# A change to a kernel

A Trainium2 kernel in raw Bass. Each change is traced through the code before it is run; then its result is given, and at the end why.

## The inputs

From the reference program:

~~~python
D_MODEL = 1024
BATCH = 1
SEQ = 512
DEPTH = 2
CHUNK = 64
HEAD_DIM = 64
A_HEADS = 8
A_LEFT_CHUNKS = 8
A_BAND = (A_LEFT_CHUNKS + 1) * CHUNK
REL_CLIP = 128
A_WIDTH = A_HEADS * HEAD_DIM
B_HEADS = 8
B_KV_HEADS = 2
B_WINDOW = 128
B_LEFT_CHUNKS = B_WINDOW // CHUNK - 1
B_BAND = (B_LEFT_CHUNKS + 1) * CHUNK
B_WIDTH = B_HEADS * HEAD_DIM
B_KV_WIDTH = B_KV_HEADS * HEAD_DIM
N_BRANCHES = 2
IN_COLS = 3 * A_WIDTH + B_WIDTH + 2 * B_KV_WIDTH + N_BRANCHES * D_MODEL
D_FF = 2816
N_EXPERTS = 8
TOP_K = 2
D_FF_EXPERT = 1408
N_DENSE = (DEPTH + 1) // 2
N_MOE = DEPTH // 2
EPS = 1e-6
NEG_INF = -1e30
kernel_name = "hybrid_chunk_relpos_swa_sink_moe"
_drawn_inputs = setup_inputs
def setup_inputs(seed: int = 0) -> dict:
    key = jax.random.key(seed)
    ks = jax.random.split(key, 20)
    def nrm(k, shape, scale):
        return jax.random.normal(k, shape, jnp.float32) * scale
    return {
        "x": nrm(ks[0], (BATCH, SEQ, D_MODEL), 1.0),
        "norm_mix": 1.0 + nrm(ks[1], (DEPTH, D_MODEL), 0.05),
        "w_in": nrm(ks[2], (DEPTH, D_MODEL, IN_COLS), D_MODEL ** -0.5),
        "b_gate": nrm(ks[3], (DEPTH, N_BRANCHES * D_MODEL), 0.1),
        "rel_bias": nrm(ks[4], (DEPTH, A_HEADS, 2 * REL_CLIP + 1), 0.1),
        "sinks": nrm(ks[5], (DEPTH, B_HEADS), 0.5),
        "w_branch_a": nrm(ks[6], (DEPTH, A_WIDTH, D_MODEL), A_WIDTH ** -0.5),
        "w_branch_b": nrm(ks[7], (DEPTH, B_WIDTH, D_MODEL), B_WIDTH ** -0.5),
        "w_out": nrm(ks[8], (DEPTH, D_MODEL, D_MODEL), D_MODEL ** -0.5),
        "norm_ffn": 1.0 + nrm(ks[9], (DEPTH, D_MODEL), 0.05),
        "ffn_w_gate": nrm(ks[10], (N_DENSE, D_MODEL, D_FF), D_MODEL ** -0.5),
        "ffn_w_up": nrm(ks[11], (N_DENSE, D_MODEL, D_FF), D_MODEL ** -0.5),
        "ffn_w_down": nrm(ks[12], (N_DENSE, D_FF, D_MODEL), D_FF ** -0.5),
        "w_router": nrm(ks[13], (N_MOE, D_MODEL, N_EXPERTS), D_MODEL ** -0.5),
        "moe_w_gate": nrm(ks[14], (N_MOE, N_EXPERTS, D_MODEL, D_FF_EXPERT), D_MODEL ** -0.5),
        "moe_w_up": nrm(ks[15], (N_MOE, N_EXPERTS, D_MODEL, D_FF_EXPERT), D_MODEL ** -0.5),
        "moe_w_down": nrm(ks[16], (N_MOE, N_EXPERTS, D_FF_EXPERT, D_MODEL), D_FF_EXPERT ** -0.5),
        "norm_final": 1.0 + nrm(ks[17], (D_MODEL,), 0.05),
    }
def setup_inputs(seed=0):
    import zlib
    import numpy as np
    out = dict(_drawn_inputs(seed))
    spreads = {}
    factors = {'b_gate': 3.989, 'rel_bias': 2.921, 'sinks': 3.804}
    for name, (base, spread) in spreads.items():
        noise = np.random.default_rng([zlib.crc32(name.encode()), seed]).standard_normal(out[name].shape)
        drawn = base * np.exp(spread * noise) if base else spread * noise
        out[name] = __import__('jax').numpy.asarray(drawn.astype(out[name].dtype))
    for name, factor in factors.items():
        out[name] = (out[name] * factor).astype(out[name].dtype)
    return out
~~~

## The kernel

This version passes the check below. Parts that the changes do not touch are left out, as marked.

~~~python
from contextlib import ExitStack
import concourse.bass as bass
from concourse import mybir
F32 = mybir.dt.float32
F32R = mybir.dt.float32r
BF16 = mybir.dt.bfloat16
U32 = mybir.dt.uint32
I32 = mybir.dt.int32
ALU = mybir.AluOpType
ACT = mybir.ActivationFunctionType
AX = mybir.AxisListType
P = 128
# ... lines 13 to 15 left out
KD = D // P
# ... lines 17 to 26 left out
UNIT = 8 * P
# ... lines 28 to 40 left out
FFN_START = N_MIX
# ... lines 42 to 44 left out
HALF_T = T // 2
# ... lines 46 to 63 left out
def build_kernel(nc, xT, g_mix, w_in, b_gate, rel_ext, sinks, w_a, w_b, w_out, g_ffn, w_gu, w_down, w_router,
                 moe_gu, moe_down, g_ffn_row, g_final_row, out):
    ctx = ExitStack()
    with ctx:
# ... lines 68 to 118 left out
        full = sb("full", [P, KF, 2, T], F32, gated_full)
# ... lines 120 to 126 left out
        def t_split(t, k2):
            if t == 3:
                return [a_both[:, KF - 2 + part, k2, :].rearrange("p (b c) -> p b c", c=HALF_T) for part in range(2)]
            at = [4 * t + 2 * part + k2 for part in range(2)]
# ... lines 131 to 133 left out
        def h_block(half, tokens):
            return full[:, 6 + 4 * half:10 + 4 * half, 0, tokens].rearrange("p (a b) c -> p a b c", b=2)
        def t_full(t):
            return full[:, 6 + 2 * t:8 + 2 * t, 1, :].rearrange("p a (b c) -> p a b c", c=HALF_T)
# ... lines 138 to 149 left out
        before = sb("before", [P, P], BF16, routed)
# ... lines 151 to 215 left out
        rms_ready, h_hi_ready, h_lo_ready = sem("rms_ready"), sem("h_hi_ready"), sem("h_lo_ready")
# ... lines 217 to 228 left out
        t_full_ready, t_hi_ready, t_lo_ready = sem("t_full_ready"), sem("t_hi_ready"), sem("t_lo_ready")
# ... lines 230 to 234 left out
        h32_ready = sem("h32_ready")
# ... lines 236 to 274 left out
        def down_turns(j, slots):
# ... lines 276 to 281 left out
            return [(sl, f, part) for sl, f, part in turns if sl < slots and f >= 0]
# ... lines 283 to 313 left out
        def x_part(part, sl):
            if sl == 0:
                return slice(P + part * P, 2 * P + part * P)
            return slice(3 * P, 3 * P + TAIL) if part else slice(P - TAIL, P)
# ... lines 318 to 384 left out
        def job_full(x):
            kind, f, j = JOBS[x]
            n, part = (FFN_START + 2 * f + j, slice(0, UNIT)) if kind == "unit" else seven_weights(f, j)
            return sums[part][:] if n is None else raw[:, n % RAW, part]
# ... lines 389 to 413 left out
        first_half, second_half = slice(0, HALF_T), slice(HALF_T, T)
# ... lines 415 to 550 left out
        def _(pool):
            pool.memset(idle[:], 0.0)
            pool.memset(eps[:], EPS).then_inc(basics, 1)
            pool.memset(ident[:], 0.0).then_inc(const_step, 1)
            pool.memset(ones[:], 1.0)
            pool.memset(mean_of[:], 1.0 / D).then_inc(basics, 1)
            pool.wait_ge(const_step, 1)
            pool.affine_select(out=ident[:], in_=ident[:], compare_op=ALU.not_equal, fill=1.0, base=0,
                               pattern=[[-1, P]], channel_multiplier=1).then_inc(basics, 1)
            pool.memset(bias_t[:, :, 0:2 * P], 0.0)
            pool.iota(alibi[:], [[-1, 2 * P]], base=P, channel_multiplier=1,
                      allow_small_or_imprecise_dtypes=True).then_inc(const_step, 1)
            pool.wait_ge(const_step, 2)
            pool.memset(alibi[HD:P, 0:2 * HD], -MASKED).then_inc(const_step, 1)
            pool.wait_ge(const_step, 3)
            pool.memset(alibi[0:HD, 0:HD], -MASKED).then_inc(const_step, 1)
            pool.wait_ge(const_step, 4)
            pool.memset(alibi[0:HD, 3 * HD:4 * HD], -MASKED).then_inc(const_step, 1)
            pool.wait_ge(const_step, 5)
            pool.sem_inc(consts, 1)
            def double_keys(layer):
                for u in K_UNITS:
                    pool.wait_ge(drained_dve, layer * N_PROJ + u + 1)
                    for own, hi, lo, other in halves(u):
                        pool.dma_start(hi[other, :], hi[own, :]).then_inc(k_doubled, 16)
                        pool.dma_start(lo[other, :], lo[own, :]).then_inc(k_doubled, 16)
            def after_step(layer, s):
                pool.wait_ge(probs_ready, layer * STEPS + min(s, STEPS - 1) + 1)
            def gate_lo(layer, g, half):
                n = MIX_START[layer] + U_GATE + g + 2
                c0, c1 = half * UNIT // 2, (half + 1) * UNIT // 2
                hi, lo = split_of(n, c0, c1)
                if half == 0:
                    pool.wait_ge(hi_ready, n + 1)
                    pool.wait_ge(lo_ready, n)
                ins = pool.tensor_tensor(lo, raw[:, n % RAW, c0:c1], hi.bitcast(F32), ALU.subtract)
                if half == 1:
                    ins.then_inc(lo_ready, 1)
                    pool.wait_ge(lo_ready, n + 1)
            def bias_rows(i):
                if i % HEADS:
                    pool.wait_ge(bias_ready, i // HEADS * 2 * HEADS + i % HEADS)
                else:
                    pool.wait_ge(rms_ready, 2 * (i // HEADS) + 1)
                pool.wait_ge(rel_copied[i // HEADS], 16)
                pool.dma_start(bias[:], bass.AP(tensor=rel_rows.tensor, offset=i * P * REL + P - 1, ap=[[REL - 1, P], [1, 2 * P]])
                               ).then_inc(bias_in, 16)
            def bias_mask(i):
                pool.wait_ge(bias_in, 16 * (i + 1))
                pool.memset(bias[0:HD, 3 * HD:4 * HD], MASKED).then_inc(bias_masked, 1)
                pool.wait_ge(bias_masked, i + 1)
            def distance_tile(layer, hh):
                H = layer * 2 * HEADS + hh
                head = step(TT * hh)["head"]
                if hh == HEADS:
                    pool.wait_ge(consts, 3)
                pool.wait_ge(nmax_ready, TT * (H - 1))
                pool.tensor_scalar(bias_t[:, H % 2, 2 * P:T], alibi[:], -2.0 ** -(head + 1), None, ALU.mult)
                pool.wait_ge(bias_ready, H)
                pool.tensor_copy(bias_t[:, H % 2, T:T + 1], sink[:, layer, head:head + 1]).then_inc(bias_ready, 1)
                pool.wait_ge(bias_ready, H + 1)
            def head_hi(layer, hh):
                H = layer * 2 * HEADS + hh
                r = step(4 * hh)["rows"]
                pool.wait_ge(y_added, H + 1)
                pool.tensor_copy(y_tiles(hh)[0][r:r + HD, :], y_sum[r:r + HD, :]).then_inc(y_hi_ready, 1)
                pool.wait_ge(y_hi_ready, H + 1)
            def head_lo(layer, hh):
                H = layer * 2 * HEADS + hh
                r = step(4 * hh)["rows"]
                y_hi, y_lo = y_tiles(hh)
                pool.tensor_tensor(y_lo[r:r + HD, :], y_sum[r:r + HD, :], y_hi[r:r + HD, :].bitcast(F32),
                                   ALU.subtract).then_inc(y_lo_ready, 1)
                pool.wait_ge(y_lo_ready, H + 1)
            def weight_sums(q, part):
                f = SEVENS[q]
                n = FFN_START + 2 * f
                gate, up = raw[:, n % RAW, :], raw[:, (n + 1) % RAW, :]
                split = lambda p, j: LOW_COUNT[JOB[("seven", SEVENS[p], j)]]
                if part == 0:
                    pool.wait_ge(raw_full[n % RAW], 16 * (n // RAW + 1))
                    pool.wait_ge(raw_full[(n + 1) % RAW], 16 * ((n + 1) // RAW + 1))
# ... lines 633 to 641 stand in the diff
                if part == 2:
                    pool.wait_ge(sums_ready, 4 * q + 2)
                    pool.wait_ge(seven_lo, split(q, 2))
                    pool.tensor_tensor(sums[2][:], gate[:, T:UNIT], sums[1][:], ALU.subtract).then_inc(sums_ready, 1)
            def low_on_pool(q):
                x = JOB[("seven", SEVENS[q], 5)]
                pool.wait_ge(seven_hi, x - 1)
                hi, lo = job_split(x)
                pool.tensor_tensor(lo, job_full(x), hi.bitcast(F32), ALU.subtract).then_inc(seven_lo_pool, 1)
            for layer in range(DEPTH):
                bias_rows(layer * HEADS)
                bias_mask(layer * HEADS)
                double_keys(layer)
                bias_rows(layer * HEADS + 1)
                bias_mask(layer * HEADS + 1)
                for hh in range(-2, 2 * HEADS - 1):
                    if hh >= -1:
                        after_step(layer, 4 * hh + 8)
                        gate_lo(layer, hh + 1, 0)
                        after_step(layer, 4 * hh + 9)
                        gate_lo(layer, hh + 1, 1)
                    if hh + 4 < HEADS:
                        bias_rows(layer * HEADS + hh + 4)
                    if hh >= 0:
                        after_step(layer, 4 * hh + 10)
                        head_hi(layer, hh)
                    if hh + 4 < HEADS:
                        bias_mask(layer * HEADS + hh + 4)
                    elif hh + 4 < 2 * HEADS:
                        distance_tile(layer, hh + 4)
                    if hh >= 0:
# ... lines 673 to 682 stand in the diff
                        if q % 2:
                            weight_sums(q, 0)
                            low_on_pool(q - 1)
                        else:
                            low_on_pool(q - 1)
                            weight_sums(q, 0)
                        weight_sums(q, 1)
                        weight_sums(q, 2)
                    low_on_pool(len(SEVENS) - 1)
            steps = [0]
            def one(ins):
                steps[0] += 1
                ins.then_inc(pool_step, 1)
                pool.wait_ge(pool_step, steps[0])
            pool.wait_ge(bias_masked, DEPTH * HEADS)
            pool.wait_ge(x_updated, 3 * KD)
            one(pool.memset(all_ones[:], 1.0))
            one(pool.memset(before[:], 1.0))
            one(pool.affine_select(out=before[:], in_=before[:], compare_op=ALU.is_gt, fill=0.0, base=0,
                                   pattern=[[1, P]], channel_multiplier=-1))
            one(pool.iota(rt[:, 0, :, :], [[0, TT], [-1, EXPERTS]], base=EXPERTS, channel_multiplier=0,
                          allow_small_or_imprecise_dtypes=True))
            one(pool.iota(rt[:, 1, :, :], [[0, TT], [SLOTS, EXPERTS]], base=0, channel_multiplier=0,
                          allow_small_or_imprecise_dtypes=True))
            for c in range(2):
                mine = slice(c * TT, (c + 1) * TT)
                one(pool.iota(entry[:, mine, 0], [[P, TT]], base=-PAD_H, channel_multiplier=1, allow_small_or_imprecise_dtypes=True))
                one(pool.iota(entry[:, mine, 1], [[2 * P, TT]], base=c - PAD_Y, channel_multiplier=2, allow_small_or_imprecise_dtypes=True))
            one(pool.iota(numbers[:], [[1, P]], base=0, channel_multiplier=0, allow_small_or_imprecise_dtypes=True))
            one(pool.iota(tile_base[:], [[-P, TT]], base=PAD_H, channel_multiplier=0, allow_small_or_imprecise_dtypes=True))
            pool.sem_inc(route_consts, 1)
            one(pool.memset(zeros[:], 0.0))
            pool.dma_start(h_dram[T:T + 1, :], zeros[:]).then_inc(zero_row_sent, 16)
            pool.wait_ge(rows_turned, TT)
            pool.memset(at_both[:].bitcast(F32), 0.0).then_inc(tail_clear, 1)
            pool.wait_ge(zero_row_sent, 16)
            pool.wait_ge(h_row_sent, 16 * TT)
            pool.wait_ge(lists_ready, 1)
            def where_used(p, sl, second_round, move):
                rows = (P, TAIL)[sl]
                if second_round or (p < N_SEC and sl == 0):
                    move(rows)
                    return
                used = (counts[0:1, p:p + 1], P) if p < N_SEC else (most[0:1, 0:1], CAP)
                with pool.If(pool.value_load(used[0], min_val=0, max_val=T) > used[1]):
                    move(rows)
                with pool.Else():
                    move(2)
            def gather(p, second_round=False):
                for sl in range(SLOTS):
                    def rows_in_slot(n):
                        pool.indirect_dma_start(
                            out=xg[0:n, sl, :], out_offset=None, in_=h_dram,
                            in_offset=bass.IndirectOffsetOnAxis(ap=lists[0:n, SLOTS * p + sl, 0:1], axis=0)).then_inc(xg_in[sl], 16)
                    if p == 0:
                        rows_in_slot((P, TAIL)[sl])
                    else:
                        where_used(p, sl, second_round, rows_in_slot)
            def sent_by(p):
                return 16 * (p if p <= LAST else p - 1)
            def next_rows(p, second_round):
                for sl in range(SLOTS):
                    pool.wait_ge(xg_in[sl], 16 * (p + 2))
                pool.wait_ge(xt_turned, 4 * (p + 2))
                gather(min(p + 2, N_SEC + MORE_SEC - 1), second_round=second_round)
            def moves(first, sections, to):
                for p in range(first, first + sections):
                    next_rows(p, first > 0)
                    for sl in range(SLOTS):
                        if p:
                            pool.wait_ge(y_sent[sl], sent_by(p))
                        pool.sem_inc(stage_free, 1)
                    for sl in range(SLOTS):
                        pool.wait_ge(y_copied, SLOTS * p + SLOTS + sl + 1)
                        where_used(p, sl, first > 0, lambda n: pool.indirect_dma_start(
                            out=to, out_offset=bass.IndirectOffsetOnAxis(ap=lists[0:n, SLOTS * p + sl, 1:2], axis=0),
                            in_=(x_rows if n == 2 else y_stage)[0:n, sl, :], in_offset=None, bounds_check=2 * T - 1, oob_is_err=False).then_inc(y_sent[sl], 16))
            gather(0)
            pool.wait_ge(xg_in[0], 16)
            pool.wait_ge(xg_in[1], 16)
# ... lines 763 to 788 left out
        def _(act_):
# ... lines 790 to 852 left out
            for layer in range(DEPTH):
# ... lines 854 to 939 left out
                for u in range(N_OUT):
# ... lines 941 to 956 left out
                    if layer == DEPTH - 1:
                        for k in H32_AT[u]:
                            if k >= 2 and k % 2 == 0:
                                A.wait_ge(lo_ready, n0 + U_OUT + 5 + (k - 2) // 2 + 1)
                            A.activation(h32(k), xs[:, k, :], ACT.Copy, scale=gains[:, gain_of(norm_i + 1), k:k + 1]).then_inc(h32_ready, 1)
                if layer == 0:
                    root(norm_i + 1)
                    def token_parts_hi(ts):
                        for t in ts:
                            A.wait_ge(t_full_ready, (2, 1, 3, 4)[t])
# ... lines 967 to 985 left out
                    def whole_h(k):
                        A.activation(h_full(k), xs[:, k, :], ACT.Copy, scale=gains[:, gain_of(1), k:k + 1]).then_inc(h32_ready, 1)
# ... lines 988 to 1154 left out
        def _(V):
            def split_lo(n, cols=UNIT):
                V.wait_ge(hi_ready, n + 1)
                hi, lo = split_of(n, 0, cols)
                V.tensor_tensor(lo, raw[:, n % RAW, 0:cols], hi.bitcast(F32), ALU.subtract).then_inc(lo_ready, 1)
            def expert_lo(done, u):
                cols = UNITS[u % M_UNITS][3]
                V.wait_ge(m_hi_ready, done + (u + 1))
                V.tensor_tensor(lo_part(u)[:, 0:cols], raw_of(u)[:, 0:cols], hi_of(u)[:, 0:cols].bitcast(F32),
                                ALU.subtract).then_inc(m_lo_ready, 1)
            def lo_of(out, full, hi):
                return V.tensor_tensor(out, full, hi.bitcast(F32), ALU.subtract)
            def sum_squares(i, k):
                V.wait_ge(squared, i + 1)
                if k == 0:
                    if i:
                        V.wait_ge(rms_ready, i // KD)
# ... lines 1172 to 1175 left out
            def h_split_lo(i):
                j, k = i // KD, i % KD
                V.wait_ge(h_hi_ready, i + 1)
                V.scalar_tensor_tensor(out=h_lo[:, k, :], in0=xs[:, k, :], scalar=gains[:, gain_of(j), k:k + 1],
                                       in1=h_hi[:, k, :].bitcast(F32), op0=ALU.mult, op1=ALU.subtract).then_inc(h_lo_ready, 1)
            def rms(j):
                V.wait_ge(norm_root, j + 1)
                if j < 3:
                    V.reciprocal(rms_inv[:], norm[:]).then_inc(rms_ready, 1)
# ... lines 1185 to 1207 left out
            for layer in range(DEPTH):
# ... lines 1209 to 1213 left out
                V.wait_ge(rms_ready, norm_i + 1)
# ... lines 1215 to 1217 left out
                for u in range(N_PROJ):
# ... lines 1219 to 1232 left out
                    for g, (own, hi, lo, other) in enumerate(halves(u)):
                        to = hi[other, :] if lo is None else lo[own, :]
                        low = V.scalar_tensor_tensor(out=to, in0=ps[own, unit_bank(u), :], scalar=SCALE if 4 <= u < 12 else 1.0,
                                                     in1=hi[own, :].bitcast(F32), op0=ALU.mult, op1=ALU.subtract)
# ... lines 1237 to 1327 left out
                def merge_lo(i, mm):
                    m = layer * KD + 2 * i + mm
                    V.wait_ge(merged_hi, m + 1)
                    V.scalar_tensor_tensor(out=merged[:, 2 * (2 * i + mm) + 1, :], in0=term(mm, 0), scalar=0.5,
                                           in1=merged[:, 2 * (2 * i + mm), :].bitcast(F32), op0=ALU.mult,
                                           op1=ALU.subtract).then_inc(merged_lo, 1)
# ... lines 1334 to 1357 left out
                for u in range(N_OUT):
# ... lines 1359 to 1361 left out
                    if layer == DEPTH - 1 and n + 2 == last:
                        V.wait_ge(hi_ready, last + 1)
                        V.tensor_tensor(router_parts()[1], router_raw, router_parts()[0].bitcast(F32), ALU.subtract).then_inc(lo_ready, 1)
                    elif layer == 0 or n + 2 < last:
                        split_lo(n + 2)
                    if u == N_OUT - 1:
                        h_split_lo((norm_i + 1) * KD + u)
                        sum_squares((norm_i + 1) * KD + u, u)
                    else:
                        sum_squares((norm_i + 1) * KD + u, u)
                        h_split_lo((norm_i + 1) * KD + u)
                    if layer == DEPTH - 1 and 2 <= u < 1 + M_SPL:
                        expert_lo(0, u - 2)
                rms(norm_i + 1)
                if layer == 0:
                    V.wait_ge(rms_ready, norm_i + 2)
                    def token_parts_lo(ts):
                        for t in ts:
                            for k2 in range(2):
                                V.wait_ge(t_hi_ready, 2 * t + k2 + 1)
                                hi, lo = t_split(t, k2)
                                lo_of(lo, t_pair(t, k2), hi).then_inc(t_lo_ready, 1)
                    def act_lo(f):
                        V.wait_ge(a_hi_ready, f + 1)
                        lo_of(a_lo[:, f, :], act_of(f), a_hi[:, f, :]).then_inc(a_lo_ready, 1)
                    def gated_up(f, up):
                        V.wait_ge(silu_ready, f + 1)
                        V.tensor_tensor(act_of(f), silu_of(f), up, ALU.mult).then_inc(act_ready, 1)
                    def job_low(x):
                        V.wait_ge(seven_hi, x - 1)
                        hi, lo = job_split(x)
                        lo_of(lo, job_full(x), hi).then_inc(seven_lo, 1)
                    def gate_scaled_in_place(f):
                        V.tensor_tensor(silu_of(f), silu_of(f), rms_inv[:], ALU.mult).then_inc(ffn_scaled, 1)
                    for x, (kind, f, j) in enumerate(JOBS):
                        if x < 2:
                            V.wait_ge(unit_done, FFN_START + x + 1)
                        else:
                            V.wait_ge(seven_done, x - 1)
                        if kind == "unit" and j == 0:
                            scaled(silu_of(f), pair_banks(f)[0]).then_inc(ffn_scaled, 1)
                        if kind == "seven":
                            q, banks = SEVENS.index(f), seven_banks(f)
                        if kind == "seven" and j == 1:
                            V.wait_ge(p1_kept, q + 1)
                            if q % 2:
                                V.wait_ge(seven_sums, 4 * q)
                            V.tensor_tensor(quarters[:, 4 * f + 2, :], quarters[:, 4 * f, :], banks[:, 2, :], ALU.add).then_inc(seven_sums, 1)
                        if kind == "seven" and j == 3:
                            V.wait_ge(seven_sums, 4 * q + 1)
                            V.tensor_tensor(quarters[:, 4 * f + 1:u3_at(f) + 1:u3_at(f) - 4 * f - 1, :], twice(quarters[:, 4 * f + 2, :]),
                                            banks[:, 4:7:2, :], ALU.add).then_inc(seven_sums, 1)
                        if kind == "seven" and j == 5:
                            V.wait_ge(seven_sums, 4 * q + 2)
                            u3 = quarters[:, u3_at(f), :]
                            if f + 1 < KF - 2:
                                V.tensor_tensor(quarters[:, 4 * f + 2:4 * f + 4, :], twice(u3), banks[:, 3:5, :], ALU.add).then_inc(seven_sums, 1)
                            else:
                                V.tensor_tensor(quarters[:, 4 * f + 2, :], u3, banks[:, 3, :], ALU.add)
                                V.tensor_tensor(u3, u3, banks[:, 4, :], ALU.add).then_inc(seven_sums, 1)
                        if kind == "seven" and j == 6:
                            V.tensor_tensor(quarters[:, 4 * f:4 * f + 2, :], quarters[:, 4 * f:4 * f + 2, :], banks[:, 1:8:6, :], ALU.add).then_inc(seven_sums, 1)
                        for y in FREED_BY[x]:
                            if not on_pool(y):
                                job_low(y)
                        if x >= len(JOBS) - 2:
                            split_lo(FFN_END + x - len(JOBS) + 2)
                        if kind == "seven" and j == 6 and f + 1 not in SEVENS:
                            V.wait_ge(seven_sums, 4 * (q + 1))
                            gate_scaled_in_place(f - 1)
                            gate_scaled_in_place(f)
                            gated_up(f - 1, act_of(f - 1))
                            gated_up(f, act_of(f))
                            act_lo(f - 1)
                            act_lo(f)
                        if kind == "unit" and j == 1:
                            gated_up(f, ps[:, pair_banks(f)[1], :])
                            if f + 1 not in SEVENS:
                                act_lo(f)
                        if kind == "seven" and j == 1 and f - 1 not in SEVENS:
                            act_lo(f - 1)
                        if x == 1:
                            V.wait_ge(h32_ready, KD)
# ... lines 1445 to 1450 stand in the diff
                            V.sem_inc(lo_ready, 2)
                    for u in range(N_DOWN):
                        n = FFN_START + N_GU + u
                        if (u + 2) % 3 == 2 and u + 2 < N_DOWN:
                            split_lo(n + 2, DOWN_TILES[2] * P)
                        else:
                            split_lo(n + 2)
                        if u % 3 == 2:
                            m = u // 3
                            V.wait_ge(unit_done, n + 1)
                            scaled(ps[:, m % 2, :], m % 2).then_inc(ffn_scaled, 1)
                            V.wait_ge(ffn_scaled, KF + m + 1)
                            V.tensor_tensor(xs[:, m, :], xs[:, m, :], ps[:, m % 2, :], ALU.add).then_inc(x_updated, 1)
                            if u == N_DOWN - 1:
                                h_split_lo(2 * KD + m)
                                sum_squares(2 * KD + m, m)
                            else:
                                sum_squares(2 * KD + m, m)
                                h_split_lo(2 * KD + m)
            V.sem_inc(m_act_ready, SLOTS)
            V.sem_inc(at_lo_ready, SLOTS)
            steps = [0]
            def link(ins):
                steps[0] += 1
                ins.then_inc(route_step, 1)
                V.wait_ge(route_step, steps[0])
            def each(a):
                return a.unsqueeze(2).to_broadcast([P, TT, EXPERTS])
            V.wait_ge(route_consts, 1)
            rank8, twice_e, lg, hit, key, first_, second, rest = (rt[:, j, :, :] for j in range(8))
            both, of_both, of_both_e = rt[:, 5:7, :, :], rt[:, 8:10, :, :], rt[:, 10:12, :, :]
            V.wait_ge(logits_turned, 1)
            V.wait_ge(rinv_ready, 1)
            halves_of = ps[:, 2, :].rearrange("p (t c) -> p t c", c=P)[:, :, 0:2 * EXPERTS].rearrange("p t (i e) -> p t e i", e=EXPERTS)
            link(V.tensor_reduce(key, halves_of, AX.X, ALU.add))
            link(V.tensor_tensor(lg, key, each(rinv[:, 3, :]), ALU.mult))
            def largest(values, chosen, top):
                link(V.tensor_reduce(top, values, AX.X, ALU.max))
                link(V.tensor_tensor(hit, values, each(top), ALU.is_equal))
                link(V.tensor_tensor(key, hit, rank8, ALU.mult))
                link(V.tensor_reduce(r1[:, 6, :], key, AX.X, ALU.max))
                link(V.tensor_tensor(chosen, key, each(r1[:, 6, :]), ALU.is_equal))
            largest(lg, first_, r1[:, 0, :])
            link(V.scalar_tensor_tensor(out=rest, in0=first_, scalar=-3.0e38, in1=lg, op0=ALU.mult, op1=ALU.add))
            largest(rest, second, r1[:, 1, :])
            V.tensor_tensor(picks[:], first_, second, ALU.add).then_inc(picks_ready, 1)
            V.tensor_tensor(r1[:, 2, :], r1[:, 1, :], r1[:, 0, :], ALU.subtract).then_inc(gap_ready, 1)
            rank, col, row, past1, past2, past3, past4, past5, past6, tails, rounds, col0 = (spot[:, j, :] for j in range(12))
            link(V.tensor_tensor(of_both_e, both, twice_e.unsqueeze(1).to_broadcast([P, 2, TT, EXPERTS]), ALU.mult))
            link(V.tensor_reduce(col0, of_both_e, AX.X, ALU.add))
            V.wait_ge(ranks_ready, 1)
            ranks = ps[:, 3, 0:TT * EXPERTS].rearrange("p (t e) -> p t e", e=EXPERTS)
            link(V.tensor_tensor(of_both, both, ranks.unsqueeze(1).to_broadcast([P, 2, TT, EXPERTS]), ALU.mult))
            link(V.tensor_reduce(rank, of_both, AX.X, ALU.add))
            for at, past in ((P, past1), (CAP, past2), (CAP + P, past3), (2 * CAP, past4), (2 * CAP + P, past5)):
                V.tensor_scalar(past, rank, float(at), None, ALU.is_ge)
            link(V.tensor_scalar(past6, rank, float(3 * CAP), None, ALU.is_ge))
            V.tensor_tensor(tails, past1, past3, ALU.add)
            link(V.tensor_tensor(rounds, past2, past4, ALU.add))
            V.tensor_tensor(tails, tails, past5, ALU.add)
            link(V.tensor_tensor(rounds, rounds, past6, ALU.add))
            V.scalar_tensor_tensor(out=col, in0=rounds, scalar=float(SLOTS * EXPERTS - 1), in1=col0, op0=ALU.mult, op1=ALU.add)
            link(V.scalar_tensor_tensor(out=row, in0=tails, scalar=-float(P), in1=rank, op0=ALU.mult, op1=ALU.add))
            V.tensor_tensor(col, col, tails, ALU.add)
            link(V.scalar_tensor_tensor(out=row, in0=rounds, scalar=-float(TAIL), in1=row, op0=ALU.mult, op1=ALU.add))
            def columns(c0, c1):
                link(V.tensor_tensor(in_column[:, :, c0:c1], numbers[:, c0:c1].unsqueeze(1).to_broadcast([P, 2 * TT, c1 - c0]),
                                     col.unsqueeze(2).to_broadcast([P, 2 * TT, c1 - c0]), ALU.is_equal))
            def entries(c, c0, c1):
                mine = slice(c * TT, (c + 1) * TT)
                return V.tensor_tensor(entry_hit[:, mine, c0:c1, :], in_column[:, mine, c0:c1].unsqueeze(3).to_broadcast([P, TT, c1 - c0, 2]),
                                       entry[:, mine, :].unsqueeze(2).to_broadcast([P, TT, c1 - c0, 2]), ALU.mult)
            columns(0, SOON)
            V.wait_ge(rows_turned, TT)
            for c in range(2):
                mine = slice(c * TT, (c + 1) * TT)
                entries(c, 0, SOON)
                V.tensor_tensor(row_hit[:, mine, :], numbers[:].unsqueeze(1).to_broadcast([P, TT, P]),
                                row[:, mine].unsqueeze(2).to_broadcast([P, TT, P]), ALU.is_equal).then_inc(places_ready, 1)
            V.tensor_copy(counts[:], ps[:, 3, 64:64 + EXPERTS])
# ... lines 1531 to 1558 left out
            def turned_x(done, sl, banks=TURN_BANKS):
                for hb in range(2):
                    V.wait_ge(xt_hi_ready, done + (2 * sl + hb + 1))
                    hi, lo = (xt[:, 4 * hb:4 * hb + 4, x_part(part, sl)] for part in range(2))
# ... lines 1563 to 1575 left out
            def section(i, first, slots, last=False):
# ... lines 1577 to 1614 left out
                if last:
                    for sl in range(slots):
                        for half in range(2):
                            V.wait_ge(last_hi, 2 * sl + half + 1)
                            hi, lo = (part[:, half * T:(half + 1) * T] for part in last_parts[sl])
# ... lines 1620 to 1699 left out
        def _(E):
# ... lines 1701 to 1714 left out
            def turn_h(t):
                if t >= 3:
                    E.wait_ge(rows_copied, t - 2)
                for k in range(KD):
                    if t == 0:
                        E.wait_ge(h32_ready, KD + k + 1)
# ... lines 1721 to 1779 left out
            for layer in range(DEPTH):
# ... lines 1781 to 1817 left out
                def first_branch(part, half):
                    mm_, k = part // 2, 2 * (part % 2) + half
                    if part == 0 and half == 0:
# ... lines 1821 to 1827 left out
                for tick in range(STEPS + 4):
# ... lines 1829 to 1866 left out
                    if 4 <= tick:
# ... lines 1868 to 1876 left out
                        for j, (kt, b, q, nq) in enumerate(products):
                            if (j >= len(products) // 2) == (half == 1):
                                out = ps[:, O_BANK + hh % 2, q * P:(q + nq) * P]
                                p_hi, p_lo = (part[:, b:b + nq, :].rearrange("p b c -> p (b c)") for part in (pT_hi, pT_lo))
# ... lines 1881 to 1921 left out
                if layer == 0:
# ... lines 1923 to 1977 left out
                    for u in range(N_DOWN):
                        n = FFN_START + N_GU + u
                        m, part = u // 3, u % 3
                        unit_ready(n)
                        if part == 0 and m >= 2:
                            E.wait_ge(x_updated, KD + m - 1)
                        for t in range(DOWN_TILES[part]):
                            f = 8 * part + t
# ... lines 1986 to 2039 left out
            def one_pass(i, first, slots, turn_next=True, opening=False):
# ... lines 2041 to 2090 left out
                for u, (what, c, j, cols) in enumerate(UNITS):
# ... lines 2092 to 2106 left out
                    else:
                        for sl, f, part in down_turns(u - DOWN0, slots):
# ... lines 2109 to 2112 left out
                            for half in part:
# ... lines 2114 to 2153 left out
            def place_last(slots):
# ... lines 2155 to 2157 left out
                for t, sl in PLACE_ORDER[slots - 1]:
                    for half in range(2):
                        if t == 0:
                            E.wait_ge(last_lo, 2 * sl + half + 1 if slots > 1 else SLOTS * (half + 1))
                        hi, lo = (part[:, half * T:(half + 1) * T] for part in last_parts[sl])
# ... lines 2163 to 2232 left out
~~~

## The check

Each version is built for the chip and then run in the instruction-level simulator with its race detector on. The run must end, and the outputs must be finite and agree with the reference within bounds. A version can fail by a data race, a semaphore race, a deadlock, NaN or inf, wrong values, a read of memory that it has not written, or a refusal by the build. The simulator fills memory that was never written with NaN and refuses most reads of bytes that still belong to an earlier tile.

## Change 1, to the kernel above

~~~diff
--- before.py
+++ after.py
@@ -633,9 +633,9 @@
                     if q:
                         pool.wait_ge(seven_lo, split(q - 1, 3))
                     pool.tensor_tensor(sums[0][:], up[:, 0:T], up[:, T:UNIT], ALU.add).then_inc(sums_ready, 1)
+                if part == 1:
                     pool.wait_ge(sums_ready, 4 * q + 1)
                     pool.tensor_tensor(sums[1][:], sums[0][:], gate[:, 0:T], ALU.subtract).then_inc(sums_ready, 1)
-                if part == 1:
                     if q:
                         pool.wait_ge(seven_lo, split(q - 1, 6))
                     pool.tensor_tensor(sums[2][:], gate[:, 0:T], up[:, 0:T], ALU.subtract).then_inc(sums_ready, 1)
@@ -673,10 +673,7 @@
                         after_step(layer, 4 * hh + 11)
                         head_lo(layer, hh)
                 if layer == 0:
-                    pool.wait_ge(h32_ready, KD)
-                    pool.wait_ge(t_full_ready, 2)
-                    pool.tensor_tensor(t_full(2), h_block(0, second_half), h_block(0, first_half), ALU.subtract).then_inc(t_full_ready, 1)
-                    pool.tensor_tensor(t_full(3), h_block(1, first_half), t_full(0), ALU.subtract).then_inc(t_full_ready, 1)
+                    pool.wait_ge(rms_ready, 2)
                     for part in range(3):
                         weight_sums(0, part)
                     for q in range(1, len(SEVENS)):
@@ -1445,6 +1442,10 @@
                             V.tensor_tensor(t_full(1), h_block(1, second_half), h_block(0, second_half), ALU.subtract).then_inc(t_full_ready, 1)
                             V.wait_ge(t_full_ready, 1)
                             V.tensor_tensor(t_full(0), t_full(1), h_block(0, first_half), ALU.add).then_inc(t_full_ready, 1)
+                        if x == 2:
+                            V.wait_ge(t_full_ready, 2)
+                            V.tensor_tensor(t_full(2), h_block(0, second_half), h_block(0, first_half), ALU.subtract).then_inc(t_full_ready, 1)
+                            V.tensor_tensor(t_full(3), h_block(1, first_half), t_full(0), ALU.subtract).then_inc(t_full_ready, 1)
                         if x in (3, 4):
                             token_parts_lo((2 * x - 6, 2 * x - 5))
                         if f and j == 0:
~~~

### Trace

1. The hunks in order.
   - Hunk 1: the write of `sums[1]`, with its wait `sums_ready >= 4q+1`, moves from `weight_sums` part 0 to the head of part 1.
   - Hunk 2: Pool loses the waits on `h32_ready` (KD) and `t_full_ready` (2) and the writes of `t_full(2)` and `t_full(3)`. It gains `pool.wait_ge(rms_ready, 2)`.
   - Hunk 3: Vector gains those two subtracts at `x == 2`, behind `V.wait_ge(t_full_ready, 2)`.

2. Hunk 1, counts. For q=0, part 0 gives `sums_ready` 1, part 1 waits 1 and then gives 2 and 3, and part 2 waits `4*q + 2` = 2 and gives 4. For q=1 the values are 5, 6, 7, 8. The order of increments is unchanged for every q, so a consumer waiting on a value sees the same tensors behind it.

3. Hunk 1, order. For odd q the loop is part 0, `low_on_pool(q - 1)`, part 1, so `sums[1]` is now written after the low part of job 5 of the previous seven.
   Could the overwrite come too early? `pool.wait_ge(seven_lo, split(q - 1, 3))` still stands before it on Pool, and the write has only moved later.
   If job 5 reads a sum, the later write is gentler than the old one. For even q `low_on_pool` already came first.
   Could it deadlock? `low_on_pool(q-1)` needs `seven_hi` of job 5 of the previous seven, an earlier job than any using the new `sums[1]`. Pool already had to pass it before `sums_ready` 4q+3. The Scalar loop is left out, but a cycle would need a split of seven q ahead of job 5 of seven q-1, against the numbering `seven_hi >= x - 1`.

4. Hunk 2, new wait. `rms(j)` ends with `V.reciprocal(...).then_inc(rms_ready, 1)` for j < 3, and layer 0 calls `rms(norm_i + 1)` after the N_OUT loop. Value 2 is therefore the second norm.
   That lies before the job loop, so Pool waits on nothing that Pool itself must supply there. Its later wait in `bias_rows(8)` asks for 3, so the counter is monotonic.

5. Hunk 2, lost ordering. Does `sums` now get written while an old user of its bytes is live? The allocation is left out.
   `rms_ready` 2 follows `norm_root` 2, which follows the square sums of the updated `xs`. The mixing products that feed `xs` are therefore finished, as is Vector work ahead of the reciprocal.
   What the old waits covered in addition includes `whole_h` on Scalar and `t_full(0)`, `t_full(1)` on Vector. Those touch `xs`, `gains` and `full`, which are live tensors of this phase. Nothing printed puts `sums` under them. The raw reads keep their `raw_full` waits in part 0.

6. Hunk 3, operands. `t_full(t)` is `full[:, 6+2t:8+2t, 1, :]`, rows 10-11 and 12-13 for t = 2, 3. `h_block` lies in rows 6-13 at index 0. Inputs and outputs are disjoint, fp32 by `full`'s dtype, in SBUF and start at partition 0. Two SBUF inputs in the same quadrant avoid the hang described in the Trainium skill's page "VectorE: DVE Perf Modes".

7. Hunk 3, data. The h blocks were waited for by `V.wait_ge(h32_ready, KD)` at x=1. `t_full(3)` reads `t_full(0)`, the second increment, and the wait for 2 closes that same-engine read, which the skill says the DRAIN alone does not. `t_full(2)` and `t_full(3)` do not feed each other. Increment 3 still belongs to t=2 and 4 to t=3, as `(2, 1, 3, 4)[t]` expects.

8. Overwrites of the source rows. At x=1 Vector writes f=0; at x=2 to x=4 the jobs write low f. Rows 6 to 13 belong to f >= 6, much later. Scalar passes `t_full_ready` 3 and 4 in `token_parts_hi` as before.

9. Deadlock through x=2. Vector reaches the new lines after `V.wait_ge(seven_done, 1)`. Does job 2 need `t_full(2)`? Vector makes the low token parts at x=3 for t=0,1 and at x=4 for t=2,3, after `seven_done` 2 and 3. Jobs 2 and 3 thus finish without any of those parts, and job 4 without t=2,3. The product at x=2 precedes the use at x=4.

10. Deadlock through Scalar. Vector also runs `job_low(y)` at x=2 before the subtracts, needing `seven_hi`. If Scalar asked for t=2 ahead of that high split, a cycle would form. The calls of `token_parts_hi` are left out. The existing t=0,1 pair has the same shape one job earlier: produced at x=1 after `job_low`. If Scalar takes t=2,3 one job after t=0,1, as Vector does, the shift matches. Nothing printed shows a cycle.

11. Weighing. Counts, operands and row lifetimes close. The riskiest new access is the read of `t_full(0)` for `t_full(3)`, closed by `V.wait_ge(t_full_ready, 2)`. Residual risk is the unseen place of `token_parts_hi` and what shares bytes with `sums`. The forecast is a pass.

Verdict before the run: it passes the check (chance of passing: 84 in 100).

### Result

The version passed the check. It also gave the right result on a Trainium2 chip.

## Why change 1 passed

A near version failed with a data race:

~~~text
RaceCondition: Single-core race (core 0)
READ(full) without proper synchronization with prior op WRITE(full) which is DVE instruction #524, but this READ is only synchronized with DVE instructions through #523.
Prior Instruction I-7591 : DVE TensorTensor wait:S[t_full_ready]>=1 out=[dt.float32@full_set+6656:[[22528, 128], [1024, 2], [1, 512]]] in=[dt.float32@full_set+8704:[[22528, 128], [1024, 2], [1, 512]], dt.float32@full_set+6144:[[22528, 128], [1024, 4], [1, 256]]] op=AluOpType.add  update:S[t_full_ready]++1
[cut]
~~~

From that version to this one:

~~~diff
--- before.py
+++ after.py
@@ -674,5 +674,4 @@
                         head_lo(layer, hh)
                 if layer == 0:
-                    pool.wait_ge(h32_ready, KD)
                     pool.wait_ge(rms_ready, 2)
                     for part in range(3):
@@ -1445,4 +1444,5 @@
                             V.tensor_tensor(t_full(0), t_full(1), h_block(0, first_half), ALU.add).then_inc(t_full_ready, 1)
                         if x == 2:
+                            V.wait_ge(t_full_ready, 2)
                             V.tensor_tensor(t_full(2), h_block(0, second_half), h_block(0, first_half), ALU.subtract).then_inc(t_full_ready, 1)
                             V.tensor_tensor(t_full(3), h_block(1, first_half), t_full(0), ALU.subtract).then_inc(t_full_ready, 1)
~~~

The easiest break is the second moved subtract on Vector. `t_full(3)` reads `t_full(0)`, which Vector itself writes one job earlier with `V.tensor_tensor(t_full(0), ...).then_inc(t_full_ready, 1)`, the second increment. While the subtract stood on Pool, `pool.wait_ge(t_full_ready, 2)` protected the read. The new `V.wait_ge(t_full_ready, 2)` at `x == 2` does so now.

The near version lacks that line. Its message names I-7591, DVE #524, with output at `full_set+6656`. That is 6*1024 + 512, row 6 at index 1, so `t_full(0)`. Its inputs at 8704 and 6144 are `t_full(1)` and `h_block(0, first_half)`. The reader is cut off. It is likely the `t_full(3)` subtract, since `t_full(2)` reads only index 0 of `full`.

The rule comes from the message and from the Trainium skill's page "VectorE: DVE Perf Modes": queue order and the DRAIN do not make a same-engine read-after-write safe. The restored wait orders the read after I-7591 completes. The near diff also drops Pool's `h32_ready` wait. Pool no longer reads `h_block`, and Vector keeps `V.wait_ge(h32_ready, KD)` at `x == 1`. That removal does not touch this race. Whether the near version would give wrong values on a chip was not run.

The trace in hindsight. The forecast was right. Step 7 decided it: it names the `t_full(0)` read, the second increment and the wait for 2, which is the pair the near message points to.



Step 3 rested on the unseen Scalar loop, step 5 on the unseen allocation of `sums`, step 8 on the unseen views of `quarters` and `act_of` and the unseen `JOBS`, and step 10 on the unseen calls of `token_parts_hi`. The checked run ended without a race or deadlock, so it settles those doubts for the simulator. The chip result was right too, though that does not prove every ordering.

To carry over. When work moves from one engine to the engine that produced its input, keep a wait on the producer's semaphore before the read, since queue order on Vector does not cover a read of a just-written tensor. Then check that the increment numbers still stand for the same tensors.
